# Issue point of the attention, mLSTM and output-weight prefetch DMAs between the gate-preparation block and the stick-breaking attention block, with the buffer and semaphore lifetimes that go with it

A Trainium2 kernel in raw Bass, reviewed for correctness before it was run.

## The reference

~~~python
import jax, jax.numpy as jnp
from jax import lax
import numpy as np
D_MODEL = 1024
BATCH = 1
SEQ = 2048
DEPTH = 1
CHUNK = 64
SB_BLOCK = 128
PLE_DIM = 256
MIX_WIDTH = D_MODEL
SB_WIDTH = MIX_WIDTH // 2
ML_WIDTH = MIX_WIDTH - SB_WIDTH
SB_HEADS = 8
SB_HEAD_DIM = SB_WIDTH // SB_HEADS
ML_HEADS = 4
ML_HEAD_DIM = ML_WIDTH // ML_HEADS
CONV_K = 4
EPS = 1e-6
SPLIT_SIZES = (SB_WIDTH, SB_WIDTH, SB_WIDTH, SB_WIDTH, ML_WIDTH, ML_WIDTH, ML_WIDTH, ML_WIDTH, ML_WIDTH, ML_HEADS, ML_HEADS)
N_IN = 4 * SB_WIDTH + 5 * ML_WIDTH + 2 * ML_HEADS
kernel_name = 'hybrid_stickbreaking_mlstm_block'
def _rmsnorm(x, w):
    xf = x.astype(jnp.float32)
    y = xf * lax.rsqrt(jnp.mean(xf * xf, axis=-1, keepdims=True) + EPS)
    return (y * w.astype(jnp.float32)).astype(x.dtype)
def _head_rmsnorm(y, w, n_heads):
    b, s, width = y.shape
    yf = y.astype(jnp.float32).reshape(b, s, n_heads, width // n_heads)
    yf = yf * lax.rsqrt(jnp.mean(yf * yf, axis=-1, keepdims=True) + EPS)
    return (yf.reshape(b, s, width) * w.astype(jnp.float32)).astype(y.dtype)
def _split_cols(u):
    bounds = []
    acc = 0
    for size in SPLIT_SIZES[:-1]:
        acc += size
        bounds.append(acc)
    return jnp.split(u, bounds, axis=-1)
def _split_heads(u, n_heads):
    b, s, width = u.shape
    return u.reshape(b, s, n_heads, width // n_heads).transpose(0, 2, 1, 3)
def _merge_heads(u):
    b, h, s, d = u.shape
    return u.transpose(0, 2, 1, 3).reshape(b, s, h * d)
def _causal_conv(u, w, bias):
    s = u.shape[1]
    k = w.shape[0]
    up = jnp.pad(u, ((0, 0), (k - 1, 0), (0, 0)))
    out = bias
    for j in range(k):
        out = out + w[j] * up[:, j:j + s]
    return out
def _stick_breaking_attention(q, k, v):
    s = q.shape[2]
    d = q.shape[3]
    scale = d ** -0.5
    outs = []
    for blk in range(s // SB_BLOCK):
        q0 = blk * SB_BLOCK
        k_end = q0 + SB_BLOCK
        qb = q[:, :, q0:k_end]
        kb = k[:, :, :k_end]
        vb = v[:, :, :k_end]
        z = jnp.einsum('bhqd,bhkd->bhqk', qb, kb).astype(jnp.float32) * scale
        t_pos = q0 + jnp.arange(SB_BLOCK)[:, None]
        s_pos = jnp.arange(k_end)[None, :]
        strict = s_pos < t_pos
        log_beta = jax.nn.log_sigmoid(z)
        log_keep = jnp.where(strict, log_beta - z, 0.0)
        after = lax.cumsum(log_keep, axis=3, reverse=True) - log_keep
        a = jnp.where(strict, jnp.exp(log_beta + after), 0.0)
        outs.append(jnp.einsum('bhqk,bhkd->bhqd', a, vb.astype(jnp.float32)))
    return jnp.concatenate(outs, axis=2).astype(q.dtype)
def _mlstm_chunkwise(q, k, v, i_pre, f_pre):
    out_dtype = q.dtype
    f32 = jnp.float32
    bsz, nh, s, d = q.shape
    nc = s // CHUNK
    def chunks(t):
        return t.astype(f32).reshape(bsz, nh, nc, CHUNK, d)
    q = chunks(q)
    k = chunks(k) * (d ** -0.5)
    v = chunks(v)
    ig = i_pre.astype(f32).transpose(0, 2, 1).reshape(bsz, nh, nc, CHUNK)
    lf = jax.nn.log_sigmoid(f_pre.astype(f32)).transpose(0, 2, 1).reshape(bsz, nh, nc, CHUNK)
    b = jnp.cumsum(lf, axis=-1)
    b_last = b[..., -1]
    g = b_last[..., None] - b + ig
    m_loc = jnp.max(g, axis=-1)
    w_loc = jnp.exp(g - m_loc[..., None])
    c_loc = jnp.einsum('bhcs,bhcsv,bhcsd->bhcvd', w_loc, v, k)
    n_loc = jnp.einsum('bhcs,bhcsd->bhcd', w_loc, k)
    def step(carry, xs):
        c_st, n_st, m_st = carry
        bl, ml, cl, nl = xs
        m_new = jnp.maximum(bl + m_st, ml)
        a = jnp.exp(bl + m_st - m_new)
        gg = jnp.exp(ml - m_new)
        c_new = a[..., None, None] * c_st + gg[..., None, None] * cl
        n_new = a[..., None] * n_st + gg[..., None] * nl
        return (c_new, n_new, m_new), (c_st, n_st, m_st)
    init = (jnp.zeros((bsz, nh, d, d), f32), jnp.zeros((bsz, nh, d), f32), jnp.zeros((bsz, nh), f32))
    xs = (jnp.moveaxis(b_last, 2, 0), jnp.moveaxis(m_loc, 2, 0), jnp.moveaxis(c_loc, 2, 0), jnp.moveaxis(n_loc, 2, 0))
    _, (c_prev, n_prev, m_prev) = lax.scan(step, init, xs)
    c_prev = jnp.moveaxis(c_prev, 0, 2)
    n_prev = jnp.moveaxis(n_prev, 0, 2)
    m_prev = jnp.moveaxis(m_prev, 0, 2)
    causal = jnp.tril(jnp.ones((CHUNK, CHUNK), dtype=bool))
    d_log = jnp.where(causal, b[..., :, None] - b[..., None, :] + ig[..., None, :], -jnp.inf)
    m_t = jnp.maximum(b + m_prev[..., None], jnp.max(d_log, axis=-1))
    w_intra = jnp.exp(d_log - m_t[..., None])
    scores = jnp.einsum('bhcld,bhcsd->bhcls', q, k) * w_intra
    carry_scale = jnp.exp(b + m_prev[..., None] - m_t)
    num = jnp.einsum('bhcls,bhcsv->bhclv', scores, v) + carry_scale[..., None] * jnp.einsum('bhcld,bhcvd->bhclv', q, c_prev)
    den = jnp.sum(scores, axis=-1) + carry_scale * jnp.einsum('bhcld,bhcd->bhcl', q, n_prev)
    h = num / jnp.maximum(jnp.abs(den), jnp.exp(-m_t))[..., None]
    return h.reshape(bsz, nh, s, d).astype(out_dtype)
def setup_inputs(seed: int = 0) -> dict:
    key = jax.random.key(seed)
    ks = jax.random.split(key, 15)
    nrm = jax.random.normal
    f32 = jnp.float32
    return {
        'x': nrm(ks[0], (BATCH, SEQ, D_MODEL), f32),
        'p': nrm(ks[1], (DEPTH, BATCH, SEQ, PLE_DIM), f32),
        'pre_norm_w': 1.0 + 0.05 * nrm(ks[2], (DEPTH, D_MODEL), f32),
        'w_in': nrm(ks[3], (DEPTH, D_MODEL, N_IN), f32) * D_MODEL ** -0.5,
        'ml_conv_w': nrm(ks[4], (DEPTH, CONV_K, 2 * ML_WIDTH), f32) * CONV_K ** -0.5,
        'ml_conv_b': 0.02 * nrm(ks[5], (DEPTH, 2 * ML_WIDTH), f32),
        'ml_i_bias': 0.1 * nrm(ks[6], (DEPTH, ML_HEADS), f32),
        'ml_f_bias': jnp.linspace(3.0, 6.0, ML_HEADS, dtype=f32)[None, :] + 0.01 * nrm(ks[7], (DEPTH, ML_HEADS), f32),
        'sb_norm_w': 1.0 + 0.05 * nrm(ks[8], (DEPTH, SB_WIDTH), f32),
        'ml_norm_w': 1.0 + 0.05 * nrm(ks[9], (DEPTH, ML_WIDTH), f32),
        'w_out': nrm(ks[10], (DEPTH, MIX_WIDTH, D_MODEL), f32) * MIX_WIDTH ** -0.5,
        'post_norm_w': 1.0 + 0.05 * nrm(ks[11], (DEPTH, D_MODEL), f32),
        'ple_w_up': nrm(ks[12], (DEPTH, PLE_DIM, D_MODEL), f32) * PLE_DIM ** -0.5,
        'ple_w_gate': nrm(ks[13], (DEPTH, D_MODEL, D_MODEL), f32) * D_MODEL ** -0.5,
        'ple_b_gate': 0.02 * nrm(ks[14], (DEPTH, D_MODEL), f32),
    }
def reference(x, p, pre_norm_w, w_in, ml_conv_w, ml_conv_b, ml_i_bias, ml_f_bias, sb_norm_w, ml_norm_w, w_out, post_norm_w, ple_w_up, ple_w_gate, ple_b_gate):
    h = x
    for i in range(DEPTH):
        u = _rmsnorm(h, pre_norm_w[i])
        proj = u @ w_in[i]
        sb_q, sb_k, sb_v, sb_z, ml_q, ml_k, ml_v, ml_o, ml_z, ml_i, ml_f = _split_cols(proj)
        y_sb = _stick_breaking_attention(_split_heads(sb_q, SB_HEADS), _split_heads(sb_k, SB_HEADS), _split_heads(sb_v, SB_HEADS))
        y_sb = _head_rmsnorm(_merge_heads(y_sb), sb_norm_w[i], SB_HEADS) * jax.nn.silu(sb_z)
        qk = jax.nn.silu(_causal_conv(jnp.concatenate([ml_q, ml_k], axis=-1), ml_conv_w[i], ml_conv_b[i]))
        ml_q, ml_k = jnp.split(qk, 2, axis=-1)
        y_ml = _mlstm_chunkwise(_split_heads(ml_q, ML_HEADS), _split_heads(ml_k, ML_HEADS), _split_heads(ml_v, ML_HEADS), ml_i + ml_i_bias[i], ml_f + ml_f_bias[i])
        y_ml = jax.nn.sigmoid(ml_o) * _merge_heads(y_ml)
        y_ml = _head_rmsnorm(y_ml, ml_norm_w[i], ML_HEADS) * jax.nn.silu(ml_z)
        y = jnp.concatenate([y_sb, y_ml], axis=-1) @ w_out[i]
        h = h + _rmsnorm(y, post_norm_w[i])
        gate = jax.nn.sigmoid(h @ ple_w_gate[i] + ple_b_gate[i])
        h = h + gate * (p[i] @ ple_w_up[i])
    return h
_drawn_inputs = setup_inputs
def setup_inputs(seed=0):
    import zlib
    import numpy as np
    out = dict(_drawn_inputs(seed))
    spreads = {}
    factors = {'ml_conv_b': 5.754, 'ml_i_bias': 64.0, 'ple_b_gate': 22.889}
    for name, (base, spread) in spreads.items():
        noise = np.random.default_rng([zlib.crc32(name.encode()), seed]).standard_normal(out[name].shape)
        drawn = base * np.exp(spread * noise) if base else spread * noise
        out[name] = __import__('jax').numpy.asarray(drawn.astype(out[name].dtype))
    for name, factor in factors.items():
        out[name] = (out[name] * factor).astype(out[name].dtype)
    return out
~~~

## The kernel before

This version passed the check below.

Parts that the change does not touch are left out, as marked.

~~~python
from contextlib import ExitStack
from types import SimpleNamespace
import concourse.bass as bass
import concourse.mybir as mybir
P = 128
F32 = mybir.dt.float32
F32R = mybir.dt.float32r
BF16 = mybir.dt.bfloat16
ALU = mybir.AluOpType
ACT = mybir.ActivationFunctionType
AX = mybir.AxisListType
SEQ, D_MODEL, PLE = 2048, 1024, 256
SB_WIDTH, ML_WIDTH = 512, 512
SB_HEADS, SB_DIM = 8, 64
ML_HEADS, ML_DIM = 4, 128
CONV_K = 4
EPS = 1e-6
SB_SCALE = SB_DIM ** -0.5
ML_SCALE = ML_DIM ** -0.5
TOK = SEQ // P
KT = D_MODEL // P
GROUP = 512
TG = SEQ // GROUP
BANKS = 4
GATES = 2 * ML_HEADS
GATE_COL = 4 * SB_WIDTH + 5 * ML_WIDTH
GROUPS = GATE_COL // GROUP
MASKED = -1e30
BIG = 2.0 ** 100
LN_MAX = 40.0
def until(engine, semaphore, count):
    if not isinstance(count, int) or count > 0:
        engine.wait_ge(semaphore, count)
def input_projection(nc, x, pre_norm_w, w_in, conv_w, conv_b, sb_norm_w, ml_norm_w, qk_hi, qk_lo, ml_t, proj_n,
                     gates_t):
    with ExitStack() as ctx:
        def sb(name, shape, dt=F32):
            return ctx.enter_context(nc.sbuf_tensor(name, shape, dt))
        def sem(name):
            return ctx.enter_context(nc.semaphore(name))
# ... lines 41 to 60 left out
        HALO = CONV_K - 1
# ... lines 62 to 66 left out
        pt = [ctx.enter_context(nc.psum_tensor(f"a_pt{i}", [P, GROUP], F32)) for i in range(2)]
        po = [ctx.enter_context(nc.psum_tensor(f"a_po{i}", [P, GROUP], F32)) for i in range(BANKS)]
# ... lines 69 to 108 left out
        FIRST_SPLITS = (range(0), range(0, 2), range(2, 4), range(4, KT))
# ... lines 110 to 152 left out
        def _(sp):
# ... lines 154 to 158 left out
            def store_qk(n, t, rows, cols):
                i = t % 2
                sp.wait_ge(staged_hi[i], 2 * n + (t // 2 + 1))
                sp.dma_start(qk_hi[rows, cols], stage_hi[i][:, 0:GROUP].bitcast(F32)).then_inc(stored_hi[i], 16)
                sp.wait_ge(evacuated[t], n + 2)
                sp.dma_start(qk_lo[rows, cols], stage_lo[i][:].bitcast(F32)).then_inc(stored_lo[i], 16)
            def store_first(q, j):
                store_qk(q - 1, j, slice(j * P, (j + 1) * P), bass.ds((q - 1) * GROUP, GROUP))
# ... lines 167 to 186 left out
            with sp.Fori(0, TG) as m:
                for t in range(TG):
                    store_qk(m + TG, t, bass.ds((m + TG) * P, P), slice(t * GROUP, (t + 1) * GROUP))
            def store(ready, g, dram, row, row_step, col):
                with sp.Fori(0, TG) as m:
                    for t in range(BANKS):
# ... lines 193 to 203 left out
            for t in range(TG):
                sp.wait_ge(evacuated[t], GROUPS * TG + 2)
                sp.dma_start(gates_t[:, t * GROUP:(t + 1) * GROUP], stage[t][0:GATES, :]).then_inc(stored[t], 16)
            for t in range(BANKS):
                sp.wait_ge(stored[t], 16 * ((GROUPS - 2) * TG + 2))
# ... lines 209 to 300 left out
        def _(dve):
# ... lines 302 to 307 left out
            def scale(q, j):
                i = j % 2
                dve.wait_ge(rstd_done, 4 * q + (j + 1))
                nc.vector.scalar_tensor_tensor(out=xn[i][:], in0=x_in[i][:], scalar=rstd[:, i:i + 1],
                                               in1=pre_w[:], op0=ALU.mult, op1=ALU.mult).then_inc(x_read, 1)
            def low(q, j):
                for h in range(2):
# ... lines 315 to 339 left out
            def weigh_gate(g, w):
                def tile(m, t):
                    dve.wait_ge(evacuated[t], m + (TG * g + 2))
                    nc.vector.tensor_tensor(stage[t], stage[t], w, ALU.mult).then_inc(staged[t], 1)
                return tile
            def convolve(g):
                def tile(m, t):
# ... lines 347 to 361 left out
                    for j in range(1, CONV_K):
                        dve.wait_ge(tap_done, TG * CONV_K * m + (CONV_K * (n + 2) + j))
                        nc.vector.scalar_tensor_tensor(out=out, in0=x_in_[:, j:j + GROUP], scalar=w[j], in1=out,
                                                       op0=ALU.mult, op1=ALU.add).then_inc(tap_done, 1)
                return tile
            def no_tiles(m, t):
# ... lines 368 to 407 left out
        def _(pe):
            PARTS = ((1, 0), (0, 1), (0, 0))
# ... lines 410 to 460 left out
            with pe.Fori(2, 4) as g:
                group(g, False)
            with pe.Fori(4, 6) as g:
                group(g, True)
            with pe.Fori(6, GROUPS) as g:
                group(g, False)
            pe.wait_ge(wg_lo_done, 1)
            for t in range(TG):
                pe.wait_ge(evacuated[t], TG * GROUPS + 1)
                for k in range(KT):
                    for n, (w_part, u_part) in enumerate(PARTS):
                        w, u = (wg_hi, wg_lo)[w_part], (uT_hi, uT_lo)[u_part]
                        mm = pe.matmul(po[t][0:GATES, :], w[:, k, :], u[:, k, t * GROUP:(t + 1) * GROUP],
                                       start=(k == 0 and n == 0), stop=(k == KT - 1 and n == 2))
                mm.then_inc(out_ready, 1)
def stick_breaking_attention(nc, qk_hi, qk_lo, proj_n, y_sb, before):
    with ExitStack() as ctx:
        def sb(name, shape, dt=F32):
            return ctx.enter_context(nc.sbuf_tensor(name, shape, dt))
        def sem(name):
            return ctx.enter_context(nc.semaphore(name))
        def psum(name, shape):
            return ctx.enter_context(nc.psum_tensor(name, shape, F32))
        PAIRS = SB_HEADS // 2
        BUFS, YS = 8, 4
        units = []
        for head in range(2):
            for i in range(TOK):
                parts = i // 4 + 1
                bounds = [(i + 1) * c // parts * P for c in range(parts + 1)]
                for c in reversed(range(parts)):
                    units.append((head, i, bounds[c], bounds[c + 1] - bounds[c], c == parts - 1, c == 0))
        UNITS = len(units)
        assert UNITS % BUFS == 0 and UNITS % YS == 0
        BEYOND_START = 4
        assert units[BEYOND_START][1] == 4
        firsts = [u for u in range(UNITS) if units[u][4]]
        E_LAG, SP_LAG, S_LAG, M_LAG, T_LAG, X_LAG, V_LAG, O_LAG = 1, 2, 3, 4, 5, 6, 7, 8
# ... lines 499 to 508 left out
        def has(it, u):
            return u >= 0 and not (isinstance(it, int) and it == PAIRS - 1 and u >= UNITS)
        kst = [sb(f"kst{s}", [P, SEQ], F32R) for s in range(2)]
        qst_hi = [sb(f"qst_hi{s}", [P, SEQ], F32R) for s in range(2)]
        qst_lo = [sb(f"qst_lo{s}", [P, SEQ], F32R) for s in range(2)]
        v = sb("b_v", [P, TOK, SB_WIDTH])
        buf = [sb(f"b_buf{s}", [P, GROUP]) for s in range(BUFS)]
# ... lines 516 to 519 left out
        consts_ready = sem("b_consts_ready")
        qk_loaded = [sem(f"qk_loaded{s}") for s in range(2)]
        start_loaded = sem("b_start_loaded")
        v_start_loaded = sem("b_v_start_loaded")
        v_loaded = sem("b_v_loaded")
        y_done = sem("y_done")
        e_done = sem("e_done")
# ... lines 527 to 531 left out
        log_masked = sem("log_masked")
        turned_done = sem("turned_done")
        aT_done = sem("aT_done")
        av_done = sem("av_done")
        o_read = sem("o_read")
        def load_head(sp, s, head, cols, loaded):
            q, k = bass.ds(head * SB_DIM, SB_DIM), bass.ds(head * SB_DIM + SB_WIDTH, SB_DIM)
            for tile, top, bottom in ((kst, qk_hi[k, cols], qk_lo[k, cols]),
                                      (qst_hi, qk_hi[q, cols], qk_hi[q, cols]),
                                      (qst_lo, qk_lo[q, cols], qk_lo[q, cols])):
                sp.dma_start(tile[s][0:SB_DIM, cols].bitcast(F32), top).then_inc(loaded, 16)
                sp.dma_start(tile[s][SB_DIM:, cols].bitcast(F32), bottom).then_inc(loaded, 16)
        def load_v(sp, tiles, loaded):
            rows = proj_n[tiles.start * P:tiles.stop * P, 0:SB_WIDTH]
            sp.dma_start(v[:, tiles, :], rows.rearrange("(j p) n -> p j n", p=P)).then_inc(loaded, 16)
        def prefetch_first(sp):
            load_head(sp, 0, 0, slice(0, GROUP), start_loaded)
            load_v(sp, slice(0, 4), v_start_loaded)
        def prefetch_rest(sp):
            load_head(sp, 0, 0, slice(GROUP, SEQ), qk_loaded[0])
            load_v(sp, slice(4, TOK), v_loaded)
            load_head(sp, 1, 1, slice(0, SEQ), qk_loaded[1])
        before(prefetch_first, prefetch_rest)
        y = [psum(f"b_y{s}", [P, GROUP]) for s in range(YS)]
        turned = [psum(f"b_turned{s}", [P, GROUP]) for s in range(2)]
        o = [psum(f"b_o{s}", [P, P]) for s in range(2)]
        block = ctx.enter_context(nc.Block())
        @block.gpsimd
        def _(pool):
            nc.gpsimd.memset(ident[:], 0.0).then_inc(zeroed, 1)
            nc.gpsimd.memset(lowest[:], 0.0).then_inc(zeroed, 1)
            pool.wait_ge(zeroed, 2)
            nc.gpsimd.affine_select(out=ident[:], in_=ident[:], compare_op=ALU.not_equal, fill=1.0, base=0,
                                    pattern=[[-1, P]], channel_multiplier=1).then_inc(consts_ready, 1)
            nc.gpsimd.affine_select(out=lowest[:], in_=lowest[:], compare_op=ALU.is_gt, fill=-BIG, base=0,
                                    pattern=[[-1, P]], channel_multiplier=1).then_inc(consts_ready, 1)
            pool.wait_ge(consts_ready, 2)
            def step(it, n):
                u = n - M_LAG
                if has(it, u) and units[u % UNITS][4]:
                    keys = units[u % UNITS][3]
                    own = buf[u % BUFS][:, keys - P:keys]
                    pool.wait_ge(log_done, it * UNITS + (u + 1 + YS))
                    nc.gpsimd.tensor_tensor(own, own, lowest[:], ALU.add).then_inc(log_masked, 1)
                n -= E_LAG
                if has(it, n) and units[n % UNITS][4]:
                    keys = units[n % UNITS][3]
                    own = buf[n % BUFS][:, keys - P:keys]
                    pool.wait_ge(ln_done, it * UNITS + (n + 1))
                    nc.gpsimd.tensor_tensor(own, own, lowest[:], ALU.add).then_inc(ln_masked, 1)
            pipeline(pool.Fori, step)
        @block.sync
        def _(sp):
            with sp.Fori(1, PAIRS) as it:
                for s in range(2):
                    sp.wait_ge(y_done, (it - 1) * UNITS + UNITS // 2 * (s + 1))
                    load_head(sp, s, 2 * it + s, slice(0, SEQ), qk_loaded[s])
        @block.tensor
        def _(pe):
            def turn(it, u):
                keys, first = units[u % UNITS][3:5]
                if first:
                    pe.wait_ge(log_masked, it * len(firsts) + rank(u))
                else:
                    pe.wait_ge(log_done, it * UNITS + (u + 1 + YS))
                pe.wait_ge(aT_done, it * UNITS + (u + 1))
                for j in range(keys // P):
                    mm = pe.transpose(turned[u % 2][:, j * P:(j + 1) * P], buf[u % BUFS][:, j * P:(j + 1) * P],
                                      ident[:])
                mm.then_inc(turned_done, 1)
            def score(it, u):
# ... lines 603 to 606 left out
                if u % UNITS in (0, UNITS // 2) and not (very_first and u == 0) or very_first and u == BEYOND_START:
                    pe.wait_ge(qk_loaded[head], 96 * it + (96 * (u // UNITS) + 96))
                pe.wait_ge(log_done, it * UNITS + (u + 1))
                q = slice(i * P, (i + 1) * P)
                out, k = y[u % YS][:, 0:keys], kst[head][:, key0:key0 + keys]
                pe.matmul(out, qst_lo[head][:, q], k, start=True, stop=False)
                pe.matmul(out, qst_hi[head][:, q], k, start=False, stop=True).then_inc(y_done, 1)
            def times_v(it, u):
# ... lines 615 to 617 left out
                if u == BEYOND_START:
                    pe.wait_ge(v_loaded, 16)
                pe.wait_ge(aT_done, it * UNITS + (u + 3))
                if first:
# ... lines 622 to 656 left out
        def _(dve):
# ... lines 658 to 660 left out
            def softplus(it, u):
# ... lines 662 to 667 left out
                nc.vector.scalar_tensor_tensor(out=b, in0=b, scalar=LN_MAX, in1=y[u % YS][:, 0:keys], op0=ALU.min,
                                               op1=ALU.max).then_inc(sp_done, 1)
            def scan(it, u):
                keys = units[u % UNITS][3]
# ... lines 672 to 677 left out
            def start(it, u):
                keys, first = units[u % UNITS][3:5]
                last_key, before = buf[u % BUFS][:, keys - 1:keys], (u - 1) % BUFS
                dve.wait_ge(sp_done, it * UNITS + (u + 1))
                until(dve, scan_done, it * UNITS + u)
                if first:
                    nc.vector.tensor_scalar_mul(last_key, last_key, -1.0).then_inc(log_done, 1)
                else:
                    nc.vector.scalar_tensor_tensor(out=last_key, in0=y[(u - 1) % YS][:, 0:1], scalar=buf[before][:, 0:1],
                                                   in1=last_key, op0=ALU.add, op1=ALU.subtract).then_inc(log_done, 1)
            def step(it, n):
# ... lines 689 to 695 left out
                if has(it, u) and units[u % UNITS][5]:
                    head, i = units[u % UNITS][0:2]
                    dve.wait_ge(av_done, it * UNITS + (u + 3))
                    nc.vector.tensor_copy(y_sb[:, i, bass.ds((it + u // UNITS) * P + head * SB_DIM, SB_DIM)],
                                          o[i % 2][:, head * SB_DIM:(head + 1) * SB_DIM]).then_inc(o_read, 1)
            pipeline(dve.Fori, step)
def split_weights(nc, tiles, raw, hi, lo, loaded, hi_done, lo_done):
    N = len(raw)
# ... lines 704 to 716 left out
                .then_inc(lo_done, 1)
    return load, high, low
ML_V = ML_DIM + 1
A, CARRY, FLOOR, KEY = range(4)
def mlstm_buffers(nc, ctx):
    def sb(name, shape, dt=F32):
        return ctx.enter_context(nc.sbuf_tensor(name, shape, dt))
    H = ML_HEADS
    return SimpleNamespace(
        ident=sb("c_ident", [P, P]),
        minus_half=sb("c_minus_half", [P, SB_HEADS + H]),
        eps=sb("c_eps", [P, SB_HEADS + H]),
        ident_b=sb("c_ident_b", [P, P], BF16),
        hidden=sb("c_hidden", [P, 2, P], BF16),
        sel=sb("c_sel", [H, H, P]),
        neg_m=sb("c_neg_m", [H, SEQ]),
        neg_m_loaded=ctx.enter_context(nc.semaphore("neg_m_loaded")),
        cols=sb("c_cols", [P, 4, H, TOK]),
        decay=sb("c_decay", [P, H, TOK]),
        state=sb("c_state", [P, H, ML_V + 3]),
        vx=[sb(f"c_vx{s}", [P, H, ML_V + 3]) for s in range(2)])
def prepare_mlstm(nc, ml, ml_i_bias, ml_f_bias, gates_t, neg_m_rows, prefetch_first, prefetch_rest):
    with ExitStack() as ctx:
        H, DV = ML_HEADS, ML_V
        def sem(name):
            return ctx.enter_context(nc.semaphore(name))
        turned = ctx.enter_context(nc.psum_tensor("g_turned", [P, GROUP], F32))
        out = [ctx.enter_context(nc.psum_tensor(f"g_out{n}", [P, GROUP], F32)) for n in range(2)]
        zeroed = sem("c_zeroed")
        consts_ready = sem("c_consts_ready")
        def row(name, shape):
            return ctx.enter_context(nc.sbuf_tensor(name, shape, F32))
        R = H * TOK
        bias = row("g_bias", [R, 2])
        i_row = row("g_i", [R, P])
        f_row = row("g_f", [R, P])
        sp_row = row("g_sp", [R, P])
        neg_b = row("g_neg_b", [R, P])
        a_row = row("g_a", [R, P])
        a_max = row("g_a_max", [R, P])
        m_row = row("g_m", [R, P])
        neg_m_row = row("g_neg_m", [R, P])
        carry_row = row("g_carry", [R, P])
        floor_row = row("g_floor", [R, P])
        key_row = row("g_key", [R, P])
        m_col = row("g_m_col", [R, 2])
        ends = row("g_ends", [1, 2, H, TOK])
        m_before = row("g_m_before", [1, H, TOK])
        neg_m_end = row("g_neg_m_end", [1, H, TOK])
        chunk_decay = row("g_chunk_decay", [1, H, TOK])
        one = row("g_one", [1, P])
        g_i_loaded = sem("g_i_loaded")
        g_f_loaded = sem("g_f_loaded")
        g_dve = sem("g_dve")
        g_act = sem("g_act")
        g_pe = sem("g_pe")
        neg_m_stored = sem("g_neg_m_stored")
        def flat(t):
            return t[:].rearrange("a h c -> a (h c)")
        block = ctx.enter_context(nc.Block())
        @block.sync
        def _(sp):
            rows = gates_t.rearrange("(g h) (c t) -> g (h c) t", g=2, t=P)
            sp.dma_start(f_row[:], rows[1]).then_inc(g_f_loaded, 16)
            with nc.allow_non_contiguous_dma("eight biases"):
                for h in range(H):
                    sp.dma_start(bias[h * TOK:(h + 1) * TOK, 1:2], ml_f_bias[0:1, h:h + 1].broadcast_to([TOK, 1]))\
                        .then_inc(g_f_loaded, 16)
                sp.dma_start(i_row[:], rows[0]).then_inc(g_i_loaded, 16)
                for h in range(H):
                    sp.dma_start(bias[h * TOK:(h + 1) * TOK, 0:1], ml_i_bias[0:1, h:h + 1].broadcast_to([TOK, 1]))\
                        .then_inc(g_i_loaded, 16)
            prefetch_first(sp)
            sp.wait_ge(g_dve, 13)
            sp.dma_start(neg_m_rows, neg_m_row[:]).then_inc(neg_m_stored, 16)
            sp.wait_ge(neg_m_stored, 16)
            prefetch_rest(sp)
            sp.dma_start(ml.neg_m[:], neg_m_rows.rearrange("(h c) t -> h (c t)", h=H)).then_inc(ml.neg_m_loaded, 16)
        @block.gpsimd
        def _(pool):
            for t in (ml.ident, m_before, ml.ident_b, ml.hidden, ml.sel, ml.state):
                nc.gpsimd.memset(t[:], 0.0).then_inc(zeroed, 1)
            nc.gpsimd.memset(one[:], 1.0).then_inc(consts_ready, 1)
            pool.wait_ge(zeroed, 1)
            nc.gpsimd.affine_select(out=ml.ident[:], in_=ml.ident[:], compare_op=ALU.not_equal, fill=1.0, base=0,
                                    pattern=[[-1, P]], channel_multiplier=1).then_inc(consts_ready, 1)
            pool.wait_ge(zeroed, 6)
            nc.gpsimd.affine_select(out=ml.ident_b[:], in_=ml.ident_b[:], compare_op=ALU.not_equal, fill=1.0, base=0,
                                    pattern=[[-1, P]], channel_multiplier=1).then_inc(consts_ready, 1)
            nc.gpsimd.affine_select(out=ml.hidden[:], in_=ml.hidden[:], compare_op=ALU.is_ge, fill=MASKED, base=0,
                                    pattern=[[0, 2], [1, P]], channel_multiplier=-1).then_inc(consts_ready, 1)
            nc.gpsimd.affine_select(out=ml.sel[:], in_=ml.sel[:], compare_op=ALU.not_equal, fill=1.0, base=0,
                                    pattern=[[-1, H], [0, P]], channel_multiplier=1).then_inc(consts_ready, 1)
            nc.gpsimd.memset(ml.minus_half[:], -0.5).then_inc(consts_ready, 1)
            nc.gpsimd.memset(ml.eps[:], EPS).then_inc(consts_ready, 1)
            for s in range(2):
                nc.gpsimd.memset(ml.vx[s][:, :, ML_DIM:DV], 1.0).then_inc(consts_ready, 1)
        @block.scalar
        def _(act):
# ... lines 816 to 822 left out
            act.wait_ge(g_dve, 12)
            nc.scalar.activation(key_row[:], a_row[:], ACT.Exp, bias=m_col[:, 1:2]).then_inc(g_act, 1)
            act.wait_ge(g_dve, 14)
            nc.scalar.activation(carry_row[:], m_row[:], ACT.Exp, bias=m_col[:, 0:1], scale=-1.0).then_inc(g_act, 1)
            act.wait_ge(g_dve, 15)
            nc.scalar.activation(floor_row[:], floor_row[:], ACT.Exp).then_inc(g_act, 1)
        @block.vector
        def _(dve):
            dve.wait_ge(g_f_loaded, 16 * (H + 1))
            nc.vector.tensor_scalar(f_row[:], f_row[:], bias[:, 1:2], -1.0, ALU.add, ALU.mult).then_inc(g_dve, 1)
            dve.wait_ge(g_act, 2)
            nc.vector.scalar_tensor_tensor(out=sp_row[:], in0=sp_row[:], scalar=LN_MAX, in1=f_row[:],
                                           op0=ALU.min, op1=ALU.max).then_inc(g_dve, 1)
            dve.wait_ge(g_dve, 2)
            nc.vector.tensor_tensor_scan(neg_b[:], sp_row[:], sp_row[:], 0.0, ALU.add, ALU.bypass)\
# ... lines 838 to 842 left out
            dve.wait_ge(g_dve, 4)
            nc.vector.tensor_tensor_scan(a_max[:], a_row[:], a_row[:], -BIG, ALU.max, ALU.bypass).then_inc(g_dve, 1)
            dve.wait_ge(g_pe, 1)
            nc.vector.tensor_copy(ends[:].rearrange("a q h c -> a (q h c)"), turned[0:1, 0:2 * R]).then_inc(g_dve, 1)
            dve.wait_ge(g_dve, 6)
            dve.wait_ge(zeroed, 2)
            for h in range(H):
                a = nc.vector.tensor_tensor_scan(m_before[:, h, 1:], ends[:, 1, h, :TOK - 1],
                                                 ends[:, 0, h, :TOK - 1], 0.0, ALU.max, ALU.subtract)
            a.then_inc(g_dve, 1)
            dve.wait_ge(g_dve, 7)
            nc.vector.tensor_tensor(neg_m_end[:], m_before[:], ends[:, 1, :, :], ALU.max).then_inc(g_dve, 1)
            dve.wait_ge(g_dve, 8)
            nc.vector.tensor_scalar_mul(neg_m_end[:], neg_m_end[:], -1.0).then_inc(g_dve, 1)
            dve.wait_ge(g_dve, 9)
            nc.vector.tensor_tensor(chunk_decay[:], m_before[:], neg_m_end[:], ALU.add).then_inc(g_dve, 2)
            dve.wait_ge(g_pe, 2)
            nc.vector.tensor_copy(m_col[:], out[0][0:R, 0:2]).then_inc(g_dve, 1)
            dve.wait_ge(g_dve, 12)
            nc.vector.tensor_scalar(neg_m_row[:], a_max[:], m_col[:, 0:1], -1.0, ALU.max, ALU.mult)\
                .then_inc(g_dve, 1)
            nc.vector.tensor_scalar(m_row[:], a_max[:], m_col[:, 0:1], None, ALU.max).then_inc(g_dve, 1)
            dve.wait_ge(g_dve, 14)
            nc.vector.tensor_tensor(floor_row[:], neg_b[:], m_row[:], ALU.subtract).then_inc(g_dve, 1)
            dve.wait_ge(g_pe, 3)
            nc.vector.tensor_copy(ml.cols[:, 0:KEY, :, :].rearrange("p q h c -> p (q h c)"), turned[:, 0:KEY * R])\
                .then_inc(g_dve, 1)
            nc.vector.tensor_scalar_mul(ml.cols[:, KEY, :, :].rearrange("p h c -> p (h c)"),
                                        turned[:, KEY * R:(KEY + 1) * R], ML_SCALE).then_inc(g_dve, 1)
            dve.wait_ge(g_pe, 4)
            nc.vector.tensor_copy(ml.decay[:].rearrange("p h c -> p (h c)"), out[1][:, 0:R]).then_inc(g_dve, 1)
        @block.tensor
        def _(pe):
            pe.wait_ge(consts_ready, 2)
            pe.wait_ge(g_dve, 5)
            pe.transpose(turned[0:1, 0:R], neg_b[:, P - 1:P], ml.ident[0:R, 0:R])
            pe.transpose(turned[0:1, R:2 * R], a_max[:, P - 1:P], ml.ident[0:R, 0:R]).then_inc(g_pe, 1)
            pe.wait_ge(g_dve, 9)
            pe.matmul(out[0][0:R, 0:1], flat(m_before), one[:, 0:1], start=True, stop=True)
            pe.matmul(out[0][0:R, 1:2], flat(neg_m_end), one[:, 0:1], start=True, stop=True).then_inc(g_pe, 1)
            pe.wait_ge(g_act, 6)
            for n, t in enumerate((a_row, carry_row, floor_row, key_row)):
                mm = pe.transpose(turned[:, n * R:(n + 1) * R], t[:], ml.ident[0:R, 0:R])
            mm.then_inc(g_pe, 1)
            pe.matmul(out[1][:, 0:R], one[:], flat(chunk_decay), start=True, stop=True).then_inc(g_pe, 1)
def mlstm_and_output_projection(nc, ml, x, w_out_tiles, post_norm_w, ml_t, proj_n, y_sb, residual, ring, w_loaded,
                                ring_loaded, ring_tiles):
    with ExitStack() as ctx:
        def sb(name, shape, dt=F32):
            return ctx.enter_context(nc.sbuf_tensor(name, shape, dt))
        def sem(name):
            return ctx.enter_context(nc.semaphore(name))
        def psum(name, shape):
            return ctx.enter_context(nc.psum_tensor(name, shape, F32))
        H, DV = ML_HEADS, ML_V
        ident, ident_b, hidden, sel, minus_half, eps = ml.ident, ml.ident_b, ml.hidden, ml.sel, ml.minus_half, ml.eps
        neg_m, cols, decay, state, vx = ml.neg_m, ml.cols, ml.decay, ml.state, ml.vx
        w_raw, qk_slots, gates = ring[0:2], ring[2:4], ring[4:6]
        w_hi = sb("c_w_hi", [P, KT, D_MODEL], F32R)
        w_lo = sb("c_w_lo", [P, KT, D_MODEL], F32R)
# ... lines 903 to 912 left out
        post_w_loaded = sem("c_post_w_loaded")
        load_w, split_hi, split_lo = split_weights(nc, w_out_tiles, w_raw, w_hi, w_lo, w_loaded, w_hi_done, w_lo_done)
        qk = [t[:].rearrange("p (j t) -> p j t", t=P) for t in qk_slots]
        x_in = [sb(f"c_x{s}", [P, D_MODEL]) for s in range(2)]
# ... lines 917 to 967 left out
        NORM_LAG, TURN_LAG, LAG = 1, 2, 3
        FIRST = 2 * LAG
# ... lines 970 to 988 left out
        def _(sp):
            def step(c, s):
                if has(c, 0):
                    until(sp, update_done, 2 * c - 2)
                    src = ml_t[:, tile(c)].rearrange("(j p) t -> p j t", p=P)
                    sp.dma_start(qk[s], src).then_inc(qk_loaded[s], 16)
                    sp.dma_start(vx[s][:, :, 0:ML_DIM],
                                 proj_n[tile(c), 2 * GROUP:3 * GROUP].rearrange("p (h d) -> p h d", h=H))\
                        .then_inc(v_loaded[s], 16)
                    until(sp, sb_y_done, c - 1)
                    until(sp, ml_gated, c - 1)
                    sp.dma_start(gates[s][:, 0:GROUP], proj_n[tile(c), GROUP:2 * GROUP]).then_inc(gates_loaded[s], 16)
                    sp.dma_start(gates[s][:, GROUP:], proj_n[tile(c), 3 * GROUP:5 * GROUP])\
                        .then_inc(gates_loaded[s], 16)
# ... lines 1003 to 1015 left out
                if isinstance(c, int) and c == TOK + 1:
                    sp.wait_ge(sb_y_done, TOK)
                    sp.wait_ge(ml_gated, TOK)
                    prefetch(range(4, len(ring)))
            def prefetch(slots):
                for n in slots:
                    sp.dma_start(ring[n][:, 0:D_MODEL], ring_tiles[n]).then_inc(ring_loaded[n], 16)
            def store(d, s):
                until(sp, h_done, d + 1)
# ... lines 1025 to 1030 left out
        def _(pe):
            def score(c, s, p):
                u = 2 * c + p
                q, k = qk[s][:, 2 * p:2 * p + 2, :], qk[s][:, H + 2 * p:H + 2 * p + 2, :]
                if p == 0:
                    pe.wait_ge(qk_loaded[s], loads(c, s, 16))
                if isinstance(c, int) and (c, p) == (0, 0):
                    pe.wait_ge(ml.neg_m_loaded, 16)
                until(pe, p_done, u)
                for i in range(2):
# ... lines 1041 to 1050 left out
            def combine(c, s, p):
                u = 2 * c + p
                if p == 0:
                    pe.wait_ge(v_loaded[s], loads(c, s, 16))
                until(pe, state_done, u - 1)
                until(pe, carried_done, u)
# ... lines 1057 to 1208 left out
        def _(dve):
            def weights_times_scores(c, p):
                until(dve, weights_done, 2 * c + p + 1)
                nc.vector.scalar_tensor_tensor(out=wt[p][:], in0=scores[:, 0, :, :], scalar=ML_SCALE, in1=wt[p][:],
                                               op0=ALU.mult, op1=ALU.mult).then_inc(p_done, 1)
            def low(t, s, half):
                until(dve, yT_hi_done, 2 * t + half + 1)
# ... lines 1216 to 1228 left out
            def norm_heads(b, s):
                until(dve, rstd_done, b + 1)
                until(dve, y_turned, 2 * b - 2)
                nc.vector.tensor_tensor(y[s][:, 0:SB_WIDTH].rearrange("p (h d) -> p h d", h=SB_HEADS),
                                        y_sb[:, at(b), :].rearrange("p a (h d) -> p (a h) d", h=SB_HEADS),
                                        rstd[:, 0:SB_HEADS].unsqueeze(2).broadcast_to([P, SB_HEADS, SB_DIM]),
                                        ALU.mult).then_inc(scaled_done, 1)
                for h in range(H):
                    i = nc.vector.scalar_tensor_tensor(
# ... lines 1238 to 1256 left out
            def divide(c, s):
                until(dve, num_done, 2 * c + 2)
                dens = num[:, :, ML_DIM]
                nc.vector.scalar_tensor_tensor(out=den[:, 0, :], in0=dens, scalar=-1.0, in1=dens,
                                               op0=ALU.mult, op1=ALU.max).then_inc(den_done, 1)
                until(dve, den_done, 3 * c + 1)
                nc.vector.tensor_tensor(den[:, 1, :], den[:, 0, :],
# ... lines 1264 to 1274 left out
            def post(d, s):
# ... lines 1276 to 1279 left out
                nc.vector.scalar_tensor_tensor(out=h_out[s][:], in0=h_out[s][:], scalar=post_rstd[:, 1:2],
                                               in1=post_w[:], op0=ALU.mult, op1=ALU.mult).then_inc(normed_done, 1)
            def step(c, s):
                st = (s - TURN_LAG) % 2
# ... lines 1284 to 1306 left out
def layer_embedding(nc, p, ple_b_gate, residual, result, ring, ring_loaded, tiles):
    with ExitStack() as ctx:
        def sb(name, shape, dt=F32):
            return ctx.enter_context(nc.sbuf_tensor(name, shape, dt))
        def sem(name):
            return ctx.enter_context(nc.semaphore(name))
        def psum(name, shape):
            return ctx.enter_context(nc.psum_tensor(name, shape, F32))
        PT = PLE // P
        LOADS = 4
# ... lines 1317 to 1344 left out
        PIECES = ((0, 4), (4, 4), (KT, PT))
# ... lines 1346 to 1437 left out
        def _(dve):
# ... lines 1439 to 1446 left out
            def step(n, j):
                t, s = LOADS * n + j, j % 2
                until(dve, stored[s], 16 * (LOADS // 2 * n + j // 2))
                for b in range(2):
                    half = slice(b * GROUP, (b + 1) * GROUP)
                    dve.wait_ge(product_done, 4 * t + (b + 1))
                    nc.vector.tensor_tensor(gate[s][:, half], product[b][:], bias[:, half], ALU.add)\
# ... lines 1454 to 1456 left out
                for b in range(2):
                    half = slice(b * GROUP, (b + 1) * GROUP)
                    dve.wait_ge(sigmoid_done, 2 * t + (b + 1))
                    dve.wait_ge(product_done, 4 * t + (b + 3))
                    nc.vector.tensor_tensor(gate[s][:, half], gate[s][:, half], product[2 + b][:], ALU.mult)\
                        .then_inc(gated, 1)
                dve.wait_ge(gated, 2 * t + 2)
# ... lines 1464 to 1468 left out
def hybrid_block(nc, x, p, pre_norm_w, w_in, ml_conv_w, ml_conv_b, ml_i_bias, ml_f_bias, sb_norm_w, ml_norm_w,
                 w_out, post_norm_w, ple_w_up, ple_w_gate, ple_b_gate, out):
    def scratch(name, shape):
        return nc.dram_tensor(name, shape, F32, kind="Internal").ap()
    qk_hi = scratch("qk_hi", [2 * SB_WIDTH, SEQ])
    qk_lo = scratch("qk_lo", [2 * SB_WIDTH, SEQ])
    ml_t = scratch("ml_t", [2 * ML_WIDTH, SEQ])
    proj_n = scratch("proj_n", [SEQ, 5 * GROUP])
    gates_t = scratch("gates_t", [GATES, SEQ])
    neg_m_rows = scratch("neg_m_rows", [ML_HEADS * TOK, P])
    residual = scratch("residual", [SEQ, D_MODEL])
    input_projection(nc, x[0], pre_norm_w, w_in[0], ml_conv_w[0], ml_conv_b, sb_norm_w, ml_norm_w,
                     qk_hi, qk_lo, ml_t, proj_n, gates_t)
    with ExitStack() as ctx:
        ring = [ctx.enter_context(nc.sbuf_tensor(f"ring{n}", [P, D_MODEL if n < 4 else 3 * GROUP], F32))
                for n in range(6)]
        ring_loaded = [ctx.enter_context(nc.semaphore(f"ring_loaded{n}")) for n in range(6)]
        ple_tiles = [w[k * P:(k + 1) * P, :] for w in (ple_w_gate[0], ple_w_up[0]) for k in range(w.shape[0] // P)]
        w_out_tiles = [w_out[0][k * P:(k + 1) * P, :] for k in range(KT)]
        w_out_loaded = [ctx.enter_context(nc.semaphore(f"w_out_loaded{n}")) for n in range(2)]
        with ExitStack() as mixers:
            ml = mlstm_buffers(nc, mixers)
            y_sb = mixers.enter_context(nc.sbuf_tensor("y_sb", [P, TOK, SB_WIDTH], F32))
            def before(first_loads, other_loads):
                def prefetch_rest(sp):
                    other_loads(sp)
                    for n in range(2):
                        sp.dma_start(ring[n][:], w_out_tiles[n]).then_inc(w_out_loaded[n], 16)
                prepare_mlstm(nc, ml, ml_i_bias, ml_f_bias, gates_t, neg_m_rows, first_loads, prefetch_rest)
            stick_breaking_attention(nc, qk_hi, qk_lo, proj_n, y_sb, before)
            mlstm_and_output_projection(nc, ml, x[0], w_out_tiles, post_norm_w, ml_t, proj_n, y_sb, residual, ring,
                                        w_out_loaded, ring_loaded, ple_tiles)
        layer_embedding(nc, p[0, 0], ple_b_gate, residual, out[0], ring, ring_loaded, ple_tiles)
_INS = ['x', 'p', 'pre_norm_w', 'w_in', 'ml_conv_w', 'ml_conv_b', 'ml_i_bias', 'ml_f_bias', 'sb_norm_w', 'ml_norm_w',
        'w_out', 'post_norm_w', 'ple_w_up', 'ple_w_gate', 'ple_b_gate']
def kernel(**inputs):
    import numpy as np
    import concourse.bacc as bacc
    from concourse.bass_utils import run_bass_kernel_spmd
    nc = bacc.Bacc("TRN2", target_bir_lowering=False, num_devices=1)
    arrays, args = {}, []
    for name in _INS:
        a = np.ascontiguousarray(inputs[name])
        arrays[f"in_{name}"] = a
        args.append(nc.dram_tensor(f"in_{name}", a.shape, mybir.dt.from_np(a.dtype), kind="ExternalInput").ap())
    out = nc.dram_tensor("out", (1, SEQ, D_MODEL), F32, kind="ExternalOutput").ap()
# ... lines 1515 to 1517 left out
~~~

## The change

The gate-preparation block should end as soon as its arithmetic is done, without its sync engine waiting for a DRAM round trip and then issuing a long run of loads before the attention can start. The bulk q/k/v loads move to the head of the attention block's sync program. They are followed by the reload of the negated row maxima and the first two output-weight tiles. The row that is stored to DRAM and the semaphore of that store become long-lived mLSTM buffers, so the store may still be in flight when the preparation block closes.

~~~diff
--- before.py
+++ after.py
@@ -472,9 +472,9 @@
                         w, u = (wg_hi, wg_lo)[w_part], (uT_hi, uT_lo)[u_part]
                         mm = pe.matmul(po[t][0:GATES, :], w[:, k, :], u[:, k, t * GROUP:(t + 1) * GROUP],
                                        start=(k == 0 and n == 0), stop=(k == KT - 1 and n == 2))
                 mm.then_inc(out_ready, 1)
-def stick_breaking_attention(nc, qk_hi, qk_lo, proj_n, y_sb, before):
+def stick_breaking_attention(nc, qk_hi, qk_lo, proj_n, y_sb, before, other_loads):
     with ExitStack() as ctx:
         def sb(name, shape, dt=F32):
             return ctx.enter_context(nc.sbuf_tensor(name, shape, dt))
         def sem(name):
@@ -543,16 +543,12 @@
                 sp.dma_start(tile[s][SB_DIM:, cols].bitcast(F32), bottom).then_inc(loaded, 16)
         def load_v(sp, tiles, loaded):
             rows = proj_n[tiles.start * P:tiles.stop * P, 0:SB_WIDTH]
             sp.dma_start(v[:, tiles, :], rows.rearrange("(j p) n -> p j n", p=P)).then_inc(loaded, 16)
-        def prefetch_first(sp):
+        def prefetch(sp):
             load_head(sp, 0, 0, slice(0, GROUP), start_loaded)
             load_v(sp, slice(0, 4), v_start_loaded)
-        def prefetch_rest(sp):
-            load_head(sp, 0, 0, slice(GROUP, SEQ), qk_loaded[0])
-            load_v(sp, slice(4, TOK), v_loaded)
-            load_head(sp, 1, 1, slice(0, SEQ), qk_loaded[1])
-        before(prefetch_first, prefetch_rest)
+        before(prefetch)
         y = [psum(f"b_y{s}", [P, GROUP]) for s in range(YS)]
         turned = [psum(f"b_turned{s}", [P, GROUP]) for s in range(2)]
         o = [psum(f"b_o{s}", [P, P]) for s in range(2)]
         block = ctx.enter_context(nc.Block())
@@ -581,8 +577,12 @@
                     nc.gpsimd.tensor_tensor(own, own, lowest[:], ALU.add).then_inc(ln_masked, 1)
             pipeline(pool.Fori, step)
         @block.sync
         def _(sp):
+            load_head(sp, 0, 0, slice(GROUP, SEQ), qk_loaded[0])
+            load_v(sp, slice(4, TOK), v_loaded)
+            load_head(sp, 1, 1, slice(0, SEQ), qk_loaded[1])
+            other_loads(sp)
             with sp.Fori(1, PAIRS) as it:
                 for s in range(2):
                     sp.wait_ge(y_done, (it - 1) * UNITS + UNITS // 2 * (s + 1))
                     load_head(sp, s, 2 * it + s, slice(0, SEQ), qk_loaded[s])
@@ -728,15 +728,17 @@
         eps=sb("c_eps", [P, SB_HEADS + H]),
         ident_b=sb("c_ident_b", [P, P], BF16),
         hidden=sb("c_hidden", [P, 2, P], BF16),
         sel=sb("c_sel", [H, H, P]),
+        neg_m_row=sb("c_neg_m_row", [H * TOK, P]),
         neg_m=sb("c_neg_m", [H, SEQ]),
+        neg_m_stored=ctx.enter_context(nc.semaphore("neg_m_stored")),
         neg_m_loaded=ctx.enter_context(nc.semaphore("neg_m_loaded")),
         cols=sb("c_cols", [P, 4, H, TOK]),
         decay=sb("c_decay", [P, H, TOK]),
         state=sb("c_state", [P, H, ML_V + 3]),
         vx=[sb(f"c_vx{s}", [P, H, ML_V + 3]) for s in range(2)])
-def prepare_mlstm(nc, ml, ml_i_bias, ml_f_bias, gates_t, neg_m_rows, prefetch_first, prefetch_rest):
+def prepare_mlstm(nc, ml, ml_i_bias, ml_f_bias, gates_t, neg_m_rows, prefetch):
     with ExitStack() as ctx:
         H, DV = ML_HEADS, ML_V
         def sem(name):
             return ctx.enter_context(nc.semaphore(name))
@@ -754,9 +756,8 @@
         neg_b = row("g_neg_b", [R, P])
         a_row = row("g_a", [R, P])
         a_max = row("g_a_max", [R, P])
         m_row = row("g_m", [R, P])
-        neg_m_row = row("g_neg_m", [R, P])
         carry_row = row("g_carry", [R, P])
         floor_row = row("g_floor", [R, P])
         key_row = row("g_key", [R, P])
         m_col = row("g_m_col", [R, 2])
@@ -769,9 +770,8 @@
         g_f_loaded = sem("g_f_loaded")
         g_dve = sem("g_dve")
         g_act = sem("g_act")
         g_pe = sem("g_pe")
-        neg_m_stored = sem("g_neg_m_stored")
         def flat(t):
             return t[:].rearrange("a h c -> a (h c)")
         block = ctx.enter_context(nc.Block())
         @block.sync
@@ -785,14 +785,11 @@
                 sp.dma_start(i_row[:], rows[0]).then_inc(g_i_loaded, 16)
                 for h in range(H):
                     sp.dma_start(bias[h * TOK:(h + 1) * TOK, 0:1], ml_i_bias[0:1, h:h + 1].broadcast_to([TOK, 1]))\
                         .then_inc(g_i_loaded, 16)
-            prefetch_first(sp)
+            prefetch(sp)
             sp.wait_ge(g_dve, 13)
-            sp.dma_start(neg_m_rows, neg_m_row[:]).then_inc(neg_m_stored, 16)
-            sp.wait_ge(neg_m_stored, 16)
-            prefetch_rest(sp)
-            sp.dma_start(ml.neg_m[:], neg_m_rows.rearrange("(h c) t -> h (c t)", h=H)).then_inc(ml.neg_m_loaded, 16)
+            sp.dma_start(neg_m_rows, ml.neg_m_row[:]).then_inc(ml.neg_m_stored, 16)
         @block.gpsimd
         def _(pool):
             for t in (ml.ident, m_before, ml.ident_b, ml.hidden, ml.sel, ml.state):
                 nc.gpsimd.memset(t[:], 0.0).then_inc(zeroed, 1)
@@ -858,9 +855,9 @@
             nc.vector.tensor_tensor(chunk_decay[:], m_before[:], neg_m_end[:], ALU.add).then_inc(g_dve, 2)
             dve.wait_ge(g_pe, 2)
             nc.vector.tensor_copy(m_col[:], out[0][0:R, 0:2]).then_inc(g_dve, 1)
             dve.wait_ge(g_dve, 12)
-            nc.vector.tensor_scalar(neg_m_row[:], a_max[:], m_col[:, 0:1], -1.0, ALU.max, ALU.mult)\
+            nc.vector.tensor_scalar(ml.neg_m_row[:], a_max[:], m_col[:, 0:1], -1.0, ALU.max, ALU.mult)\
                 .then_inc(g_dve, 1)
             nc.vector.tensor_scalar(m_row[:], a_max[:], m_col[:, 0:1], None, ALU.max).then_inc(g_dve, 1)
             dve.wait_ge(g_dve, 14)
             nc.vector.tensor_tensor(floor_row[:], neg_b[:], m_row[:], ALU.subtract).then_inc(g_dve, 1)
@@ -1488,15 +1485,17 @@
         w_out_loaded = [ctx.enter_context(nc.semaphore(f"w_out_loaded{n}")) for n in range(2)]
         with ExitStack() as mixers:
             ml = mlstm_buffers(nc, mixers)
             y_sb = mixers.enter_context(nc.sbuf_tensor("y_sb", [P, TOK, SB_WIDTH], F32))
-            def before(first_loads, other_loads):
-                def prefetch_rest(sp):
-                    other_loads(sp)
-                    for n in range(2):
-                        sp.dma_start(ring[n][:], w_out_tiles[n]).then_inc(w_out_loaded[n], 16)
-                prepare_mlstm(nc, ml, ml_i_bias, ml_f_bias, gates_t, neg_m_rows, first_loads, prefetch_rest)
-            stick_breaking_attention(nc, qk_hi, qk_lo, proj_n, y_sb, before)
+            def before(prefetch):
+                prepare_mlstm(nc, ml, ml_i_bias, ml_f_bias, gates_t, neg_m_rows, prefetch)
+            def other_loads(sp):
+                sp.wait_ge(ml.neg_m_stored, 16)
+                sp.dma_start(ml.neg_m[:], neg_m_rows.rearrange("(h c) t -> h (c t)", h=ML_HEADS))\
+                    .then_inc(ml.neg_m_loaded, 16)
+                for n in range(2):
+                    sp.dma_start(ring[n][:], w_out_tiles[n]).then_inc(w_out_loaded[n], 16)
+            stick_breaking_attention(nc, qk_hi, qk_lo, proj_n, y_sb, before, other_loads)
             mlstm_and_output_projection(nc, ml, x[0], w_out_tiles, post_norm_w, ml_t, proj_n, y_sb, residual, ring,
                                         w_out_loaded, ring_loaded, ple_tiles)
         layer_embedding(nc, p[0, 0], ple_b_gate, residual, out[0], ring, ring_loaded, ple_tiles)
 _INS = ['x', 'p', 'pre_norm_w', 'w_in', 'ml_conv_w', 'ml_conv_b', 'ml_i_bias', 'ml_f_bias', 'sb_norm_w', 'ml_norm_w',
~~~

## The check

The check is the build for the chip, then a run in the instruction-level simulator with its race detector on. The run must end, and the outputs must be finite and agree with the reference within bounds. The ways it can end:

A. it passes
B. a data race: two accesses to the same memory (SBUF, PSUM or DRAM) that nothing orders, a PSUM bank conflict among them
C. a semaphore race: a wait that different increments can meet, or an increment or clear that is not ordered with a wait and can change what the wait sees
D. deadlock or hang: instructions wait on each other for ever, whether the build finds the cycle, the simulator stops, or the run times out
E. NaN or inf turns up in an output or on the way
F. wrong values: finite, but they differ from the reference by more than the check allows
G. a read of memory that was never written or still holds another tile's data, or an access out of bounds
H. the build refuses the kernel: no space, an operand or instruction that the hardware rules do not allow, or a check of the builder such as low-precision accumulation
I. the chip stops the program with an error

## The review, before the run

The change moves DMA issue across a block boundary, so the risk lies in lifetimes, in semaphore counts and in the order of the DRAM round trip.

**`neg_m_row` lifetime.** DVE writes it at `g_dve` 13. The counts are one each up to 9, +2 for `chunk_decay` to 11, `m_col` 12, `neg_m_row` 13. SP waits `sp.wait_ge(g_dve, 13)` and then stores it. The store can now outlive `prepare_mlstm`, whose `ExitStack` frees the `g_` rows. The row comes from `mlstm_buffers` and lives in `mixers`, so no later tensor takes its bytes while the store reads them. Nothing else shown writes it. SP's later `wait_ge(ml.neg_m_stored, 16)` also closes the read before the attention block ends.

**`neg_m_stored`.** One DMA increments it by 16 and one wait asks for 16. It moved to `ml` as well, so it is not released with an increment pending.

**DRAM `neg_m_rows`.** The write is ordered before the read by that wait, on the SP that issues the read. The rearrangement is unchanged and `H` is spelled `ML_HEADS`. The destination `ml.neg_m` is read by PE in the last mixer block behind `pe.wait_ge(ml.neg_m_loaded, 16)`, still one increment of 16.

**q/k loads.** `load_head` issues six DMAs, 96 in all. PE waits `96 * it + 96` at u = 4 on the first trip for head 0, and at `UNITS // 2` for head 1. Row blocks 0 to 3 give one unit each, so u = 0..3 use only columns below 512. Those columns are still fetched by `prefetch` under `start_loaded`. Both q/k loads precede `sp.Fori(1, PAIRS)` in program order, so the totals on `qk_loaded` are unchanged.

**Reuse of `kst` and `qst`.** There are 4·(1+2+3+4) = 40 units per head and `UNITS` is 80. The loop overwrites slot 0 after `y_done` 40 and slot 1 after 80. PE reaches those counts only after its own waits of 96 on each slot, so the first loads have landed. An early pass of a wait by a later trip's increments is excluded.

**`v`.** Tiles 4 to 15 increment `v_loaded` once, and `times_v` waits 16 at `BEYOND_START`. The first four tiles stay on `v_start_loaded`.

**`w_out` tiles.** `other_loads` loads `ring[0]` and `ring[1]` once each on `w_out_loaded`. No attention tensor aliases the ring, and `split_weights` receives the same semaphores with the same first increments.

**Deadlock.** SP issues the q/k/v loads before any wait in the new block. Its first wait is for a store that is already issued and depends on nothing in the attention block. `y_done` is reached independently of `other_loads`. No cycle exists.

**Other lifetimes.** `kst`, `qst` and `v` are allocated before `before(prefetch)`, so the preparation temporaries lie elsewhere. The PSUM tensors are allocated after preparation closes, as they were. The input projection's stores were already complete before the earlier prefetches, and the moved loads run later still.

**Python scope.** `other_loads` is defined before the call and captured by the sync function. The local `before` inside `start` shadows only there. Each shown use of the old row name was renamed.

**Shapes and numerics.** The row is [64, 128] fp32 from partition 0, the same as `a_max` and the DRAM target. No arithmetic changed.

**Least trusted place: SBUF space in the last mixer phase.** The row costs 512 bytes per partition for the whole mixer lifetime, where before it was released with preparation. In the lines shown the attention phase holds about 48 KiB of q/k, 32 KiB of v, 16 KiB of buffers, 32 KiB of `y_sb`, 28 KiB of ring and 19 KiB of mLSTM buffers, about 175 KiB, and preparation adds a few more. The output phase holds 64 KiB of split weights plus ring, `y_sb` and mLSTM buffers, about 143 KiB, and its remaining buffers are partly hidden. The SBUF page of the Trainium skill gives about 208 KiB usable, so only a margin already below 512 bytes would make the build fail. Nothing shown says it is that tight.

Chances: A 88%, B 3%, C 1.5%, D 1.5%, E 0.5%, F 1%, G 1%, H 3%, I 0.5%.

Forecast: A

## The result

The version passed the check.

## Why

The version passed, and the shown lines, with the pass of the version before, account for it: the change takes no count or ordering wait from a moved load.

**The DRAM round trip.** The store `sp.dma_start(neg_m_rows, ml.neg_m_row[:])` is issued in the preparation block after `sp.wait_ge(g_dve, 13)`, the count that the row's own DVE instruction completes. The reload now sits in the next block, behind `sp.wait_ge(ml.neg_m_stored, 16)` on the issuing engine. One store gives exactly 16. Without that wait, nothing shown would order the DRAM read after the write. The DMA page of the Trainium skill says that sharing a queue or engine does not order a dependent transfer. That variant was not run.

**Row and semaphore lifetime.** Both now live in `mlstm_buffers`, so they survive the end of `prepare_mlstm` while the store is in flight. In the lines shown, the attention stage's SBUF tensors are allocated before `before(prefetch)`. The next shown SBUF allocations belong to the output stage, after SP has waited for the store. Whether a row left local would have caused a visible fault is therefore not settled. The longer lifetime removes the question.

**Loads ahead of the loop.** In the attention block's SP code, the first-trip q/k loads stand before `with sp.Fori(1, PAIRS) as it:`, whose first wait is for `y_done` 40. PE waits for 96 on `qk_loaded[0]` at `u == BEYOND_START`, which is unit 4.

Moving these loads below the loop would have made a cycle. SP would wait for 40 score units before issuing them, while PE, having finished four units, would wait for them. That variant was not run.

**Counts and reuse.** Each `load_head` is six DMAs of 16, so 96. Each head has 4·(1+2+3+4) = 40 units. SP reloads slot 0 only after `y_done` 40 and slot 1 only after 80. PE passes the 96-wait on a slot before it can bring `y_done` to the value that lets SP reload it. A later trip's increments therefore cannot meet an earlier wait, and the reload cannot overtake the reads. Units 0 to 3 use only the first 512 columns and the first four value tiles, which `prefetch` still loads on separate semaphores.

**Space.** Moving the row from `g_` to `c_` leaves the preparation peak unchanged: the attention tensors are already allocated there and the version before fitted. After preparation closes, the attention block and the output stage each hold 512 bytes per partition and one semaphore more than before. In the lines shown the attention block stays below the preparation peak, so the output stage is the one whose growth that peak does not cover. The build accepted both.

**Not settled.** The lines that wait for `stored_hi` and `stored_lo`, and those that wait for the first q/k/v pieces, are left out. The passing version before issued the same loads earlier, which supports the DRAM ordering. No timing is shown, so the evidence does not say whether the change saves any time.

## On a chip

The pass is in a simulator, so real DMA completion order stays open. The moved transfers whose waits are shown are guarded by full-count waits (16 or 96), which the DMA page of the Trainium skill gives as the signal that data has landed. No chip run and no speed measurement are shown.

## The review in hindsight

The forecast was right. The deciding step was to check the new place of each moved load against both sides: "Its first wait is for a store that is already issued and depends on nothing in the attention block", together with the 40/80 unit count against the 96-waits. With "SP issues the q/k/v loads before any wait in the new block", they close deadlock and early wait passage for the moved q/k loads.

There are small gaps. The claim that the input projection's stores "were already complete before the earlier prefetches" is asserted without a line. The firmer argument was that the version before passed while issuing the same loads earlier.

The space section added up three phases. It could have closed two of them at once: the preparation phase holds all the attention tensors plus the `g_` rows, and its total does not change. The attention phase grows by the row but stays below that total, so the output phase was the one left to check. The semaphore that now lives through the output stage was not counted against the hardware limit.

## What to carry to other kernels

When a DMA is moved to another block, check at least three things: that the buffer and semaphore it uses stay allocated until the transfer has landed and been waited for, that a read of what it wrote still comes behind a wait for its full count, on the engine that issues the read or on one that this engine waits for in turn, and that it is still issued before any wait of its own engine that other engines can meet only with its data. Count the units that can finish without the moved load, and compare that count with each wait the loading engine now meets before it issues that load. When a buffer's lifetime is lengthened, find which phase's total really grows; a phase that already held the buffer does not.
